# A change to a kernel

A Trainium2 kernel in Tile. Each change is traced through the code before it is run; then its result is given, and at the end why.

## The inputs

From the reference program:

~~~python
D_MODEL = 1024
BATCH = 1
SEQ = 1024
DEPTH = 1
GRID_W = 64
CTX_LEN = 256
DA_HEAD_DIM = 64
DA_V_DIM = 2 * DA_HEAD_DIM
DA_WIDTH = D_MODEL // 2
DA_HEADS = DA_WIDTH // DA_V_DIM
QK_COLS = DA_HEADS * DA_HEAD_DIM
SG_CHUNK = 128
SG_GROUP_DIM = 128
SG_WIDTH = D_MODEL - DA_WIDTH
SG_GROUPS = SG_WIDTH // SG_GROUP_DIM
MIX_WIDTH = DA_WIDTH + SG_WIDTH
KV_LO = 2 * QK_COLS
KV_HI = 4 * QK_COLS + DA_WIDTH
IN_COLS = KV_HI + 2 * SG_WIDTH
Q_BLOCK = 128
ROPE_THETA = 10000.0
MOE_GROUPS = 4
MOE_EXPERTS_PER_GROUP = 8
N_EXPERTS = MOE_GROUPS * MOE_EXPERTS_PER_GROUP
MOE_TOP_K = 2
D_EXPERT = D_MODEL
MOE_BLOCK = 128
EPS = 1e-5
DEEPNORM_ALPHA = (2.0 * DEPTH) ** 0.25
DEEPNORM_BETA = (8.0 * DEPTH) ** -0.25
kernel_name = 'hybrid_diffattn_sgmlp_hmoe_dit_block'
~~~

The reference program's inputs, by name, type and shape:

~~~text
x: float32 [1, 1024, 1024]
c: float32 [1, 1024]
ctx: float32 [1, 256, 1024]
c_ctx: float32 [1024]
w_mod: float32 [1, 1024, 6144]
b_mod: float32 [1, 6144]
w_in: float32 [1, 1024, 2560]
lam_q1: float32 [1, 64]
lam_k1: float32 [1, 64]
lam_q2: float32 [1, 64]
lam_k2: float32 [1, 64]
subln_g: float32 [1, 128]
sg_ln_g: float32 [1, 512]
sg_ln_b: float32 [1, 512]
sg_w: float32 [1, 4, 128, 128]
sg_b: float32 [1, 4, 128]
w_out: float32 [1, 1024, 1024]
ln1_g: float32 [1, 1024]
ln1_b: float32 [1, 1024]
router_group_w: float32 [1, 1024, 4]
router_group_b: float32 [1, 4]
router_expert_w: float32 [1, 1024, 32]
router_expert_b: float32 [1, 32]
exp_w_gate: float32 [1, 32, 1024, 1024]
exp_w_up: float32 [1, 32, 1024, 1024]
exp_w_down: float32 [1, 32, 1024, 1024]
ln2_g: float32 [1, 1024]
ln2_b: float32 [1, 1024]
~~~

## The kernel

This version passes the check below. Parts that the changes do not touch are left out, as marked.

~~~python
import math
from contextlib import ExitStack
import numpy as np
import concourse.bass as bass
import concourse.tile as tile
from concourse import mybir
from concourse._compat import with_exitstack
F32 = mybir.dt.float32
F32R = mybir.dt.float32r
BF = mybir.dt.bfloat16
I32 = mybir.dt.int32
U32 = mybir.dt.uint32
AF = mybir.ActivationFunctionType
OP = mybir.AluOpType
AX = mybir.AxisListType
P = 128
D = 1024
KT = D // P
L = 1024
LC = 256
LK = L + LC
NT = L // P
NKT = LK // P
H = 4
NE = 32
NG = 4
EPG = 8
TCUT = 832
WB = 4, 9, 9
LA, LB = 3, 2
TCUT6 = 512
NGP = 8
EPS = 1e-5
ALPHA = 2.0 ** 0.25
# ... lines 35 to 40 stand in the diff
def hybrid_block_kernel(ctx, tc, x, c, cx, c_ctx, w_mod, b_mod, w_in, lam_q1, lam_k1, lam_q2,
                        lam_k2, subln_g, sg_ln_g, sg_ln_b, sg_w, sg_b, w_out, ln1_g, ln1_b,
                        rg_w, rg_b, re_w, re_b, ew_gate, ew_up, ew_down, ln2_g, ln2_b,
                        rope_cos, rope_sin, out, dbg=None):
    nc = tc.nc
    SB = lambda st, name, side=None: st.enter_context(
        tc.tile_pool(name=name, bufs=1, reuse_waits="tile", **({"side": side} if side else {})))
    PS = lambda st, name, side=None: st.enter_context(
        tc.tile_pool(name=name, bufs=1, reuse_waits="tile", space=bass.MemoryType.PSUM,
                     **({"side": side} if side else {})))
    dram = ctx.enter_context(tc.tile_pool(name="dram", bufs=1, space=bass.MemoryType.DRAM))
    sg_d = dram.tile([4, P, L], F32, name="sg_d")
    v_d = dram.tile([NKT, P, HALF], F32, name="v_d")
    const = SB(ctx, "const")
    ident = const.tile([P, P], F32, name="ident")
    ones = const.tile([P, P], F32, name="ones")
    lam_s = const.tile([P, 2], F32, name="lam_s")
    nlam = const.tile([P, 1], F32, name="nlam")
    eps_t = const.tile([P, 1], F32, name="eps")
    jp = const.tile([P, P], I32, name="jp")
    nc.gpsimd.iota(jp, pattern=[[1, P]], base=0, channel_multiplier=-1)
    nc.vector.tensor_scalar(ident, jp, 0.0, None, op0=OP.is_equal)
    nc.vector.memset(ones, 1.0)
    nc.vector.memset(eps_t, EPS)
    gemm = ExitStack()
    hp = SB(gemm, "hT")
    hH = hp.tile([P, KT, L], F32R, name="hH")
    hL = hp.tile([P, KT, L], F32R, name="hL")
    psg = PS(gemm, "psg")
    bank = lambda: psg.tile([P, HALF], F32, name="bank", tag="bank", bufs=8)
    st = ExitStack()
    wp = SB(st, "wqk")
    xst = ExitStack()
    xp = SB(xst, "xload")
    mod = ExitStack()
# ... lines 76 to 82 left out
    nc.scalar.activation(sc32[:, :, 0:2], sc_raw, AF.Silu)
    nc.scalar.copy(scT, sc32[:, :, 0:2])
    bm = sp.tile([P, HALF], F32, name="bm")
    nc.gpsimd.memset(bm, 0.0)
    for n in range(4):
        nc.scalar.dma_start(bm[32 * n:32 * n + 2], row_bcast(b_mod[0, n * HALF:(n + 1) * HALF], 2))
    xt = {}
    def load_x(i):
        xt[i] = xp.tile([P, D], F32, name=f"xt{i}", tag="xt", bufs=4)
        src = x[0, i * P:(i + 1) * P, :] if i < NT else cx[0, (i - NT) * P:(i - NT + 1) * P, :]
        nc.sync.dma_start(xt[i], src)
# ... lines 94 to 104 left out
    raw = sp.tile([P, KT, HALF], F32, name="raw")
    def xT_bank(tiles, k):
        b = bank()
        for n, i in enumerate(tiles):
            nc.tensor.transpose(b[:, n * P:(n + 1) * P], xt[i][:, k * P:(k + 1) * P], ident)
# ... lines 110 to 116 left out
    for k in range(KT):
        b = xT_bank(range(4), k)
        (nc.vector.tensor_copy if k % 2 else nc.scalar.copy)(raw[:, k, :], b)
    mb = bank()
    for k in range(KT):
        w = wm.pop(k)
        for n in range(4):
            nc.tensor.matmul(mb[32 * n:32 * n + 32], sc32[:, k], w[:, n * HALF:(n + 1) * HALF],
# ... lines 125 to 127 left out
    for j in range(4):
        nc.tensor.transpose(mt[:, j * P:(j + 1) * P], bm[:, j * P:(j + 1) * P], ident)
    mtv = mt.rearrange("p (j s h v) -> p s h j v", j=4, s=2, h=2)
    nc.vector.tensor_copy(shT.rearrange("p (h j) v -> p h j v", h=2), mtv[:, 0, :, :, 0:2])
    nc.vector.tensor_scalar(scp.rearrange("p (h j) v -> p h j v", h=2), mtv[:, 1, :, :, 0:2], 1.0, None, op0=OP.add)
    for k in range(KT):
        f = full(HALF)
        if k % 2:
            nc.scalar.activation(f, raw[:, k, :], AF.Identity, bias=shT[:, k, 0:1], scale=scp[:, k, 0:1])
        else:
            nc.vector.tensor_scalar(f, raw[:, k, :], scp[:, k, 0:1], shT[:, k, 0:1], op0=OP.mult, op1=OP.add)
        nc.scalar.copy(hH[:, k, 0:HALF], f)
        nc.vector.tensor_sub(hL[:, k, 0:HALF], f, hH[:, k, 0:HALF])
    mod.close()
    att = ExitStack()
    kqv = SB(att, "kqv", "right")
    room = lambda name, dt: kqv.tile([P, L], dt, name=name, tag="raw", bufs=12)
    QR, KS = {}, {}
    for p in range(2):
        for j in range(2):
            QR[j, p] = room("qr", F32)
        for h in (2 * p, 2 * p + 1):
            for j in range(2):
                KS[j, h] = room("ks", F32R)
    KC = kqv.tile([P, 2, H, LC], F32R, name="kc", tag="kc", bufs=1)
    ctxp = ExitStack()
# ... lines 154 to 156 left out
    def modulate_rest(tiles, dH, dL, v, k):
        b = xT_bank(tiles, k)
        n = len(tiles) * P
        f = full(HALF)
        if k % 2:
            nc.vector.tensor_scalar(f[:, :n], b[:, :n], scp[:, k, v:v + 1], shT[:, k, v:v + 1], op0=OP.mult, op1=OP.add)
        else:
            nc.scalar.activation(f[:, :n], b[:, :n], AF.Identity, bias=shT[:, k, v:v + 1], scale=scp[:, k, v:v + 1])
        nc.scalar.copy(dH, f[:, :n])
        nc.vector.tensor_sub(dL, f[:, :n], dH)
    qk = ExitStack()
    rp = SB(qk, "rope", "right")
    cosT = rp.tile([P, L], F32, name="cosT")
    sinT = rp.tile([P, L], F32, name="sinT")
    def split_wblk(w):
        wh = wp.tile([P, KT, P], F32R, name="wh", tag="wh", bufs=2)
        wl = wp.tile([P, KT, P], F32R, name="wl", tag="wl", bufs=2)
        for k in range(0, KT, 4):
            nc.scalar.copy(wh[:, k:k + 4], w[:, k:k + 4])
# ... lines 176 to 183 left out
    def rope(b, T, dst):
# ... lines 185 to 190 left out
        if dst is None:
            dst = rp.tile([P, HALF], F32, name="rk", tag="rk", bufs=2)
# ... lines 193 to 211 left out
    md_d = dram.tile([4, D], F32, name="md_d")
    def mod_rows(m2p, qs):
        accs = []
        for q in qs:
            acc = m2p.tile([P, D], F32, name="macc", tag="macc", bufs=2)
# ... lines 217 to 225 left out
        for q, acc in zip(qs, accs):
# ... lines 227 to 233 left out
    rows = None
    for n, (kind, j, p) in enumerate(blocks):
# ... lines 236 to 262 left out
        if n == 0:
            xst.close()
            m2p = SB(xst, "mod2")
            rows = mod_rows(m2p, range(2))
        else:
            next(rows, None)
    for _ in rows:
# ... lines 270 to 303 left out
    rows = mod_rows(SB(m2st, "mod2b", "right"), range(2, 4))
# ... lines 305 to 423 left out
        pool, bufs = (ringW, 8) if k >= 4 else (kqv, 12)
# ... lines 425 to 436 left out
    def prep_ops(h):
        p, e = divmod(h, 2)
        QA[h] = ap_.tile([P, 2, L], F32R, name="QA", tag="QA", bufs=2)
        if e == 0:
            QB[p] = ap_.tile([P, 2, L], F32R, name="QB", tag="QB", bufs=2)
        rows, other = slice(e * 64, e * 64 + 64), slice(64 - e * 64, 128 - e * 64)
        def op(j, t):
            cols = slice(t * HALF, (t + 1) * HALF)
            src = QR[j, p][rows, cols]
            nc.scalar.activation(QA[h][rows, j, cols], src, AF.Copy, scale=0.125)
            nc.scalar.activation(QA[h][other, j, cols], src, AF.Copy, scale=0.125)
            nc.vector.scalar_tensor_tensor(QB[p][rows, j, cols], src, 0.125, QA[h][rows, j, cols],
                                           op0=OP.mult, op1=OP.subtract)
        return [lambda j=j, t=t: op(j, t) for t in range(2) for j in range(2)]
    todo = prep_ops(0)
    for _ in range(2):
        todo.pop(0)()
    V = ap_.tile([P, NKT, HALF], F32, name="V")
# ... lines 455 to 459 left out
    def scores(n, j):
        h, i = units[n]
        p, e = divmod(h, 2)
        rows = slice(e * 64, e * 64 + 64)
        s = pss.tile([P, 3 * HALF], F32, name="S", tag="S", bufs=2)
        q = slice(i * P, (i + 1) * P)
# ... lines 466 to 468 left out
        for a, kt in keys:
            nc.tensor.matmul(s[:, a:a + kt.shape[-1]], QB[p][rows, j, q], kt[rows], start=False, stop=True)
# ... lines 471 to 473 left out
        nc.vector.tensor_reduce(st_[:, j:j + 1], s[:, 0:LK], axis=AX.X, op=OP.max, negate=True)
        pr = ap_.tile([P, LK], F32, name=f"p{j}", tag=f"p{j}", bufs=3 - j)
        acc = s1t[:, h, i:i + 1] if j == 0 else st_[:, 2:3]
        EXP[n, j] = nc.scalar.activation(pr, s[:, 0:LK], AF.Exp, bias=st_[:, j:j + 1], accum_out=acc).ins
        PA[n, j] = pr
        if j == 1:
            nc.vector.reciprocal(st_[:, 3:4], st_[:, 2:3])
            nc.vector.scalar_tensor_tensor(st_[:, 4:5], st_[:, 3:4], nlam, s1t[:, h, i:i + 1], op0=OP.mult, op1=OP.mult)
            MIX[n] = nc.vector.scalar_tensor_tensor(PA[n, 0], pr, st_[:, 4:5], PA[n, 0], op0=OP.mult, op1=OP.add).ins
    def transp(n, *gs):
# ... lines 484 to 487 left out
        for g in gs:
            ks = range(4 * g, min(4 * g + 4, NKT))
            for m, k in enumerate(ks):
                nc.tensor.transpose(bkA[:, m], PA[n, 0][:, k * P:(k + 1) * P], ident)
            nc.scalar.copy(AT[n][:, ks[0]:ks[-1] + 1], bkA[:, 0:len(ks)])
    OP_ = {}
    def av(n, half):
# ... lines 495 to 497 left out
        if half == 0:
            OP_[n] = bkB[:, n % 4]
        for k in range(half * 5, half * 5 + 5):
            nc.tensor.matmul(OP_[n], AT[n][:, k], V[:, k, h * P:(h + 1) * P], start=k == 0, stop=k == NKT - 1)
        if half == 1:
            nc.scalar.copy(oS[h][:, i, :], OP_[n])
            sq = ap_.tile([P, P], F32, name="sq", tag="sq", bufs=2)
            nc.scalar.activation(sq, OP_[n], AF.Square, accum_out=ssq[i >= OB[1]][:, h, i - OB[i >= OB[1]]:i - OB[i >= OB[1]] + 1])
    def out_rms(n):
        st_ = s1t[:, :, OB[n]:OB[n + 1]]
        nc.vector.tensor_mul(st_, st_, st_)
        nc.vector.scalar_tensor_tensor(ssq[n], st_, EPS * P, ssq[n], op0=OP.mult, op1=OP.add)
# ... lines 510 to 513 left out
    def gate_fetch():
        G0["f"] = ap_.tile([P, 2, L], F32, name="QA", tag="QA", bufs=2)[:, 0, 0:HALF].rearrange("p (g t) -> p g t", g=4)
        nc.sync.dma_start(G0["f"], sg_d.rearrange("g c t -> c g t")[:, :, 0:P])
    def gate_split():
        e = ap_.tile([P, 2, L], F32R, name="QB", tag="QB", bufs=2)
        MH[0, 1] = [e[:, 1, t * HALF:(t + 1) * HALF].rearrange("p (g t) -> p g t", g=4) for t in range(2)]
        nc.scalar.copy(MH[0, 1][0], G0["f"])
        nc.vector.tensor_sub(MH[0, 1][1], G0["f"], MH[0, 1][0])
    MH, Y, R = {}, {}, {}
    def gate_mm(part):
        if part == 0:
            Y[0] = pso.tile([P, D], F32, name="y", tag="y", bufs=3)
        hi, lo = MH[0, 1]
        steps = [(k, lhs, rhs) for k in KORD[:4] for lhs, rhs in ((hi, WH[k]), (hi, WL[k]), (lo, WH[k]))]
        for n_, (k, lhs, rhs) in list(enumerate(steps))[4 * part:4 * part + 4]:
            for n in range(2):
                sl = slice(n * HALF, (n + 1) * HALF)
                nc.tensor.matmul(Y[0][:, sl], lhs[:, k % 4], rhs[:, sl], start=n_ == 0, stop=False)
    fetch_at = {4: 4, 6: 5, 8: 6, 14: 7, 15: 0, 16: 1, 22: 2, 24: 3}
    split_at = {6: 4, 8: 5, 14: 6, 15: 7, 16: 0, 22: 1, 24: 2, 26: 3}
    for n in range(NU + 3):
# ... lines 535 to 549 left out
        if 0 < n < NU:
            with tc.issue_after(EXP[n, 0]), tc.issue_after(MIX[n - 1]):
                if todo:
                    todo.pop(0)()
# ... lines 554 to 560 left out
            pst.close()
            pso = PS(pst, "pso")
        if n >= NU:
            gate_mm(n - NU)
    out_rms(1)
    ast.close()
    rout = ExitStack()
    post = SB(rout, "post", "right")
    LG = post.tile([P, NT, NGP + NE], F32, name="LG")
    g2b = post.tile([P, D], F32, name="g2b")
    POS1 = post.tile([P, NT, NE], F32, name="POS1")
    RH = post.tile([P, NT, NE, 5], BF, name="RH")
    RI = post.tile([P, NT, 2], BF, name="RI")
    slot1 = post.tile([P, P], F32, name="slot1")
    ovend = post.tile([P, NE], F32, name="ovend")
    ovst = post.tile([P, NE], F32, name="ovst")
    nov = post.tile([P, 1], I32, name="nov")
# ... lines 578 to 586 stand in the diff
        d = [(e - 1, "d", k) for k in range(KT)] if e else []
        if e < NE and e:
            seq = g[:4]
            for k in range(5):
                seq += [d[k]] + g[4 + 2 * k:6 + 2 * k]
            seq += g[14:] + d[5:]
# ... lines 593 to 598 stand in the diff
    NSLOT = len(slots)
# ... lines 600 to 611 stand in the diff
    pstp = PS(tpst, "pstp", "right")
    tpo = lambda: pstp.tile([P, 4, P], F32, name="tpo", tag="tpo", bufs=2)
    def mix_part(i, part):
        hi = lp.tile([P, 4, P], F32R, name="mh", tag="mh", bufs=4)
        lo = lp.tile([P, 4, P], F32R, name="ml", tag="ml", bufs=4)
        f = lp.tile([P, 4, P], F32, name="mf", tag="mf", bufs=3)
        if part:
            nc.sync.dma_start(f, sg_d.rearrange("g c t -> c g t")[:, :, i * P:(i + 1) * P])
            nc.scalar.copy(hi, f)
            nc.vector.tensor_sub(lo, f, hi)
        else:
            n = int(i >= OB[1])
            for h in range(H):
                nc.vector.tensor_scalar(f[:, h], oS[h][:, i], orms[n][:, h, i - OB[n]:i - OB[n] + 1], None, op0=OP.mult)
            b = tpo()
            for h in range(H):
                nc.tensor.transpose(b[:, h], f[:, h], ident)
            nc.scalar.activation(hi, b, AF.Copy, scale=sub)
            nc.vector.scalar_tensor_tensor(lo, b, sub, hi, op0=OP.mult, op1=OP.subtract)
        MH[i, part] = hi, lo
    def out_mm(i, part):
# ... lines 633 to 635 left out
        hi, lo = MH.pop((i, part))
        ks = KORD[:4] if part else KORD[4:]
        steps = [(k, lhs, rhs) for k in ks for lhs, rhs in ((hi, WH[k]), (hi, WL[k]), (lo, WH[k]))]
# ... lines 639 to 641 left out
        for (k, lhs, rhs), n in halves:
            sl = slice(n * HALF, (n + 1) * HALF)
            nc.tensor.matmul(y[:, sl], lhs[:, k % 4], rhs[:, sl], start=k == 4 and rhs is WH[k] and lhs is hi,
                             stop=k == 3 and lhs is lo)
    def ln_stats(pool, r, n):
        st_ = pool.tile([P, 2, 6], F32, name="bs", tag="bs", bufs=n)
        mv_ = pool.tile([P, 4], F32, name="mv_", tag="mv_", bufs=n)
        for m in range(2):
            nc.vector.bn_stats(st_[:, m], r[:, m * HALF:(m + 1) * HALF])
# ... lines 651 to 653 left out
        nc.vector.scalar_tensor_tensor(mv_[:, 3:4], mv_[:, 0:1], -1.0, mv_[:, 2:3], op0=OP.mult, op1=OP.mult)
# ... lines 655 to 666 left out
    for n, a in enumerate((ln1_g[0], ln1_b[0], md_d[2], md_d[1])):
        nc.sync.dma_start(ab8[:, n], a.rearrange("(k p) -> k p", p=P))
    nc.vector.scalar_tensor_tensor(ab8[:, 0], ab8[:, 2], 1.0, ab8[:, 0], op0=OP.add, op1=OP.mult)
    nc.vector.scalar_tensor_tensor(ab8[:, 1], ab8[:, 2], 1.0, ab8[:, 1], op0=OP.add, op1=OP.mult)
    nc.vector.tensor_add(ab8[:, 1], ab8[:, 1], ab8[:, 3])
    b = tpo()
    for n in range(2):
        nc.tensor.transpose(b[:, 0, n * KT:(n + 1) * KT], ab8[:, n], ident[0:KT, 0:KT])
# ... lines 675 to 681 left out
    for n, w in enumerate((rw2, rwb)):
        nc.vector.tensor_mul(w, rw, abT[:, n, :, None].to_broadcast([P, KT, NL]))
        nc.vector.tensor_reduce(rsum[:, n], w.rearrange("p k e -> p e k"), axis=AX.X, op=OP.add)
    rb = lp.tile([P, 2, NGP + NE], F32, name="rb")
    nc.gpsimd.memset(rb, -3e38)
    nc.sync.dma_start(rb[:, 1, 0:NG], row_bcast(rg_b[0]))
    nc.sync.dma_start(rb[:, 1, NGP:], row_bcast(re_b[0]))
# ... lines 689 to 691 left out
    nc.vector.tensor_copy(rb[:, 0], bsum[:, 0:NGP + NE])
    nc.vector.tensor_add(rb[:, 1], bsum[:, NGP + NE:], rb[:, 1])
# ... lines 694 to 696 left out
    nc.sync.dma_start(ga, row_bcast(ln1_g[0]))
    nc.sync.dma_start(ba, row_bcast(ln1_b[0]))
    nc.sync.dma_start(SC2, row_bcast(md_d[2]))
    nc.sync.dma_start(SH2, row_bcast(md_d[1]))
# ... lines 701 to 704 left out
    nc.vector.scalar_tensor_tensor(SC2, SC2, 1.0, ga, op0=OP.add, op1=OP.mult)
    nc.vector.tensor_scalar(ga, ga, ALPHA, None, op0=OP.mult)
    nc.vector.tensor_scalar(ba, ba, ALPHA, None, op0=OP.mult)
    nc.sync.dma_start(g2b, row_bcast(md_d[3]))
# ... lines 709 to 714 left out
    def residual(i):
        R[i] = X1.pop(i)
        y = Y.pop(i)
        for sl in (slice(0, HALF), slice(HALF, D)) if i == NT - 1 else (slice(0, D),):
            RES[i] = nc.vector.scalar_tensor_tensor(R[i][:, sl], R[i][:, sl], ALPHA, y[:, sl], op0=OP.mult, op1=OP.add)
    def logits(i):
        r = R[i]
        tT = lp.tile([P, KT, P], F32, name="tT", tag="tT", bufs=2)
        for g in range(2):
            b = tpo()
            for m in range(4):
                nc.tensor.transpose(b[:, m], r[:, (4 * g + m) * P:(4 * g + m + 1) * P], ident)
            nc.scalar.copy(tT[:, 4 * g:4 * g + 4], b)
# ... lines 728 to 732 left out
    def norm1(i):
# ... lines 734 to 738 left out
        for eng, sl in ((nc.vector, slice(0, cut)), (nc.gpsimd, slice(cut, D))):
# ... lines 740 to 743 left out
        if i == NT - 1:
            for _ in range(LB):
                load_chunk(LATE.pop(0))
        nc.gpsimd.tensor_mul(r, r, ga)
        nc.gpsimd.tensor_add(r, r, ba)
        (nc.gpsimd if i < NT - 1 else nc.sync).dma_start(f_d[i * P:(i + 1) * P, :], r)
    def finish(i):
        residual(i)
        lg = logits(i)
        mv_ = MV[i] = ln_stats(lp, R[i], 2)
        off = lp.tile([P, NGP + NE], F32, name="off", tag="off", bufs=2)
        nc.vector.scalar_tensor_tensor(off, rb[:, 0], mv_[:, 3:4], rb[:, 1], op0=OP.mult, op1=OP.add)
        nc.vector.scalar_tensor_tensor(LG[:, i], lg, mv_[:, 2:3], off, op0=OP.mult, op1=OP.add)
    nc.gpsimd.iota(slot1, pattern=[[1, P]], base=1, channel_multiplier=0, allow_small_or_imprecise_dtypes=True)
    nc.gpsimd.iota(iotae, pattern=[[1, NE]], base=0, channel_multiplier=0, allow_small_or_imprecise_dtypes=True)
    gid = lp.tile([P, NG, EPG], F32, name="gid")
    nc.gpsimd.iota(gid, pattern=[[1, NG], [0, EPG]], base=0, channel_multiplier=0, allow_small_or_imprecise_dtypes=True)
    pcol = lp.tile([P, 1], F32, name="pcol")
    nc.gpsimd.iota(pcol, pattern=[[0, 1]], base=0, channel_multiplier=1, allow_small_or_imprecise_dtypes=True)
    before = post.tile([P, P], BF, name="before")
    nc.vector.tensor_scalar(before, jp, 0.0, None, op0=OP.is_gt)
    nc.vector.memset(onesb, 1.0)
    for i in range(NT):
        nc.gpsimd.memset(RH[:, i, :, 0], float(P * (i - NE)))
        nc.gpsimd.memset(RI[:, i, 0:1], float(P * (i - NE)))
    nc.vector.tensor_copy(RH[:, :, :, 1], pcol[:, :, None].to_broadcast([P, NT, NE]))
# ... lines 770 to 777 stand in the diff
        em = post.tile([P, NE], F32, name="em", tag="em", bufs=2)
        nc.vector.max(GX[:, i], LG[:, i, 0:NGP])
        nc.vector.max_index(ix, GX[:, i], LG[:, i, 0:NGP])
        nc.vector.tensor_copy(xf[:, 0:1], ix[:, 0:1])
        nc.vector.tensor_scalar(em, gid.rearrange("p g e -> p (g e)"), xf[:, 0:1], -1e30, op0=OP.not_equal, op1=OP.mult)
        nc.vector.tensor_add(em, em, LG[:, i, NGP:])
        nc.vector.max(EX[:, i], em)
        nc.vector.max_index(ix, EX[:, i], em)
        nc.vector.tensor_copy(xf[:, 1:3], ix[:, 0:2])
        nc.vector.tensor_scalar(A1[:, i], iotae, xf[:, 1:2], None, op0=OP.is_equal)
        nc.vector.tensor_scalar(A2[:, i], iotae, xf[:, 2:3], None, op0=OP.is_equal)
        nc.vector.tensor_add(Ab[:, i], A1[:, i], A2[:, i])
    def weights():
        gd, gs, e2, w1, w2 = (post.tile([P, NT, n], F32, name=a) for a, n in
                              (("gd", NG), ("gs", 1), ("e2", 1), ("w1", 1), ("w2", 1)))
        bc = lambda t_, n: t_.to_broadcast([P, NT, n])
        nc.vector.tensor_sub(gd, LG[:, :, 0:NG], bc(GX[:, :, 0:1], NG))
        nc.scalar.activation(gd, gd, AF.Exp)
        nc.vector.tensor_sub(e2, EX[:, :, 1:2], EX[:, :, 0:1])
        nc.scalar.activation(e2, e2, AF.Exp)
        nc.vector.tensor_reduce(gs, gd, axis=AX.X, op=OP.add)
        nc.vector.scalar_tensor_tensor(w1, e2, 1.0, gs, op0=OP.add, op1=OP.mult)
        nc.vector.reciprocal(w1, w1)
        nc.vector.tensor_mul(w2, w1, e2)
        nc.vector.tensor_mul(A1, A1, bc(w1, NE))
        nc.vector.tensor_mul(A2, A2, bc(w2, NE))
        nc.vector.tensor_add(A1, A1, A2)
        for n in range(3):
            nc.vector.tensor_copy(RH[:, :, :, 2 + n], A1)
            if n < 2:
                nc.vector.tensor_sub(A1, A1, RH[:, :, :, 2 + n])
    EARLY = NT - 2
    for n in range(3):
        load_x1(n)
# ... lines 812 to 817 stand in the diff
        else:
            nxt = None
        out_mm(i, part)
        if nxt:
            mix_part(*nxt)
        if not part:
            load_x1(i + 3)
            if i == NT - 2:
                for j in range(waves[1], waves[-2]):
                    load_chunk(j)
            if i == NT - 1:
                for _ in range(LA):
                    load_chunk(LATE.pop(0))
            finish(i)
            norm1(i)
# ... lines 833 to 852 stand in the diff
    for a in XE:
        nc.gpsimd.memset(a, 0.0)
    lst.close()
# ... lines 856 to 907 stand in the diff
            sl = slice(4 * g, 4 * g + 4)
            for m in range(4):
# ... lines 910 to 941 stand in the diff
            b = tpb()
            sl = slice(4 * g, 4 * g + 4)
            for m in range(4):
                nc.tensor.transpose(b[:, m], HID[e][:, (4 * g + m) * P:(4 * g + m + 1) * P], ident)
# ... lines 946 to 979 stand in the diff
        split_chunk(1)
# ... lines 981 to 1013 stand in the diff
            h_T(NE - 1)
    l2g, l2b = [mid.tile([P, D], F32, name="raw", tag="wor", bufs=2) for _ in range(2)]
    nc.sync.dma_start(l2g, row_bcast(ln2_g[0]))
    nc.sync.dma_start(l2b, row_bcast(ln2_b[0]))
    mst.close()
# ... lines 1019 to 1025 stand in the diff
        em_ = op_.tile([P, NE], F32, name="em_")
# ... lines 1027 to 1040 stand in the diff
        nc.vector.tensor_reduce(pc, pw, axis=AX.X, op=OP.add)
        nc.vector.tensor_scalar(pc, pc, sm[:, 1:2], None, op0=OP.subtract)
        rw_ = op_.tile([P, NT, 5, NE], F32, name="rw_")
        rh_ = op_.tile([P, NT, 5], F32, name="rh_")
        rhb = op_.tile([P, NT, 5], BF, name="rhb")
        for i in range(NT):
            nc.vector.tensor_mul(rw_[:, i], RH[:, i].rearrange("p e c -> p c e"), em_[:, None, :].to_broadcast([P, 5, NE]))
        nc.vector.tensor_reduce(rh_, rw_, axis=AX.X, op=OP.add)
        nc.vector.tensor_copy(rhb, rh_)
        oh_ = op_.tile([P, NT, P], BF, name="oh_")
        nc.vector.tensor_tensor(oh_, pc[:, :, None].to_broadcast([P, NT, P]),
                                slot1[:, None, :].to_broadcast([P, NT, P]), op=OP.is_equal)
# ... lines 1053 to 1059 stand in the diff
            hi = op_.tile([P, KT, P], F32R, name=tag + "h")
            lo = op_.tile([P, KT, P], F32R, name=tag + "l")
            for g in range(2):
                b = pov.tile([P, 4, P], F32, name="otp", tag="otp", bufs=1)
                sl = slice(4 * g, 4 * g + 4)
                for m in range(4):
                    nc.tensor.transpose(b[:, m], srct[:, (4 * g + m) * P:(4 * g + m + 1) * P], ident)
                nc.scalar.copy(hi[:, sl], b)
                nc.vector.tensor_sub(lo[:, sl], b, hi[:, sl])
            return hi, lo
        def product(w, mh, ml, name):
            acc = pov.tile([P, D], F32, name=name)
            for k in range(KT):
                r = op_.tile([P, D], F32, name="orw", tag="orw", bufs=4)
                nc.sync.dma_start(r, w[0, bass.ds(er, 1), k * P:(k + 1) * P, :].rearrange("o p e -> (o p) e"))
                hi = op_.tile([P, D], F32R, name="ohi", tag="ohi", bufs=2)
                lo = op_.tile([P, D], F32R, name="olo", tag="olo", bufs=2)
                nc.scalar.copy(hi, r)
                nc.vector.tensor_sub(lo, r, hi)
                for lhs, rhs, first, last in ((mh, hi, True, False), (mh, lo, False, False), (ml, hi, False, True)):
                    for n in range(2):
                        sl = slice(n * HALF, (n + 1) * HALF)
                        nc.tensor.matmul(acc[:, sl], lhs[:, k], rhs[:, sl], start=first and k == 0, stop=last and k == KT - 1)
            return acc
        xh, xl = halves(oxe, "ox")
        ag = product(ew_gate, xh, xl, "oag")
        au = product(ew_up, xh, xl, "oau")
        hs = op_.tile([P, D], F32, name="ohs")
        nc.scalar.activation(hs, ag, AF.Silu)
        hid = op_.tile([P, D], F32, name="ohid")
        nc.vector.tensor_mul(hid, hs, au)
        hh, hl = halves(hid, "oh")
        ad = product(ew_down, hh, hl, "oad")
        ys = op_.tile([P, D], F32, name="oys")
        nc.vector.scalar_tensor_tensor(ys, ad, wv_, g2b, op0=OP.mult, op1=OP.mult)
        add_rows(ys, idx)
        nc.vector.tensor_scalar(bcnt, bcnt, 1.0, None, op0=OP.add)
    ost.close()
    tst = ExitStack()
    tp_ = SB(tst, "tail")
    rr = []
    for i in range(NT):
        rr.append(tp_.tile([P, D], F32, name=f"f{i}"))
        nc.sync.dma_start(rr[i], f_d[i * P:(i + 1) * P, :])
# ... lines 1104 to 1119 left out
def _rope_tables():
    half, width, theta = 16, 64, np.float32(10000.0)
    inv = theta ** (-np.arange(half, dtype=np.float32) / np.float32(half))
    pos = np.arange(L)
    row, col = (pos // width).astype(np.float32), (pos % width).astype(np.float32)
    d = np.arange(P) % (4 * half)
    ang = np.where((d < 2 * half)[:, None], row[None, :] * inv[d % half][:, None], col[None, :] * inv[d % half][:, None])
    sign = np.where(d % (2 * half) < half, -1.0, 1.0).astype(np.float32)
    ang = ang.astype(np.float32)
    return np.cos(ang), np.sin(ang) * sign[:, None]
def kernel(**inputs):
# ... lines 1131 to 1134 left out
    for name in _INS:
        a = np.ascontiguousarray(inputs[name])
        arrays[f"in_{name}_dram"] = a
        args.append(nc.dram_tensor(f"in_{name}_dram", a.shape, mybir.dt.from_np(a.dtype), kind="ExternalInput").ap())
    for name, a in zip(("rope_cos", "rope_sin"), _rope_tables()):
        a = np.ascontiguousarray(a, dtype=np.float32)
        arrays[f"{name}_dram"] = a
        args.append(nc.dram_tensor(f"{name}_dram", a.shape, F32, kind="ExternalInput").ap())
    args.append(nc.dram_tensor("out_0_dram", (1, L, D), F32, kind="ExternalOutput").ap())
# ... lines 1144 to 1147 left out
~~~

## The check

Each version is built for the chip and then run in the instruction-level simulator with its race detector on. The run must end, and the outputs must be finite and agree with the reference within bounds. A version can fail by a data race, a semaphore race, a deadlock, NaN or inf, wrong values, a read of memory that it has not written, or a refusal by the build. The simulator fills memory that was never written with NaN and refuses most reads of bytes that still belong to an earlier tile. Tile gives a tile its slot at its first write; tiles of one tag take their slots in the order in which the code first writes them, while other ready work may be reordered; a deadlock over slots is found when the kernel is built. The race detector takes semaphore waits and drains, with what follows from them, as order. Queue order serves between TensorE's matmuls and transposes, except in the row-tile case below; on another engine it does not order a compute instruction's write after an earlier compute instruction's read, whatever the distance. It also counts as data races, when nothing orders them, two engines on one PSUM bank and 32-partition quadrant, reads included; two matmuls from different row tiles of one tiling mode into one bank and quadrant; and two Pool instructions in which different Q7 cores both read or both write the same 16 partitions, the cores being counted from each operand's start partition. A wait on an engine's compute instruction covers its earlier compute instructions. Most reads of SBUF or PSUM bytes last written under another tensor's name are refused, padding included.

## Change 1, to the kernel above

~~~diff
--- before.py
+++ after.py
@@ -35,6 +35,8 @@
 LAM_INIT = 0.8 - 0.6
 HALF = 512
 RINGA = 5
+NBIG = 18
+SMALL = 64
 def row_bcast(ap, n=P):
     return bass.AP(tensor=ap.tensor, offset=ap.offset, ap=[[0, n]] + [list(a) for a in ap.ap])
 @with_exitstack
@@ -578,9 +580,25 @@
     iotae = post.tile([P, NE], F32, name="iotae")
     bcnt = post.tile([P, 1], F32, name="bcnt")
     onesb = post.tile([P, P], BF, name="onesb")
+    identb = post.tile([P, NE], BF, name="identb")
     Ab = post.tile([P, NT, NE], BF, name="Ab")
+    POS0 = post.tile([P, NT], F32, name="POS0")
+    kb = post.tile([P, NE], F32, name="kb")
+    rkrow = post.tile([P, NE], F32, name="rkrow")
+    prow = post.tile([P, NE], F32, name="prow")
+    pint = post.tile([P, NE], I32, name="pint")
+    half = post.tile([P, 1], F32, name="half")
     t_d = dram.tile([L, D], F32, name="t_d")
     f_d = dram.tile([L, D], F32, name="f_d")
+    turns = [(0, False), (NBIG, True), (NBIG + 1, True)]
+    big, small = list(range(1, NBIG)), list(range(NBIG + 2, NE))
+    nb, ns, done = len(big), len(small), 0
+    for n in range(nb + ns):
+        if (n + 1) * ns // (nb + ns) > done:
+            turns.append((small[done], True))
+            done += 1
+        else:
+            turns.append((big[n - done], False))
     stream = []
     for e in range(NE + 1):
         g = [(e, m, k) for k in range(KT) for m in "gu"] if e < NE else []
@@ -593,6 +611,9 @@
             stream += seq
         else:
             stream += g + d
+    loads = [j for j, c in enumerate(stream) if c[0] == 0] + [j for j, c in enumerate(stream) if c[0]]
+    turn_of = {j: n for n, j in enumerate(loads)}
+    KNOWN = sum(c[0] == 0 for c in stream)
     rings = [(kqv, "raw", 4), (mid, "wor", 2), (mid, "g1b", 1), (mid, "o0", 2), (mid, "o1", 2),
              (ringW, "raw", 8), (kqv, "raw", 8)]
     slots = [r for r in rings for _ in range(r[2])]
@@ -600,12 +621,21 @@
     waves = [sum(r[2] for r in rings[:n]) for n in range(len(rings) + 1)]
     rawc = {}
     src = {"g": ew_gate, "u": ew_up, "d": ew_down}
-    def load_chunk(j):
-        if j < len(stream):
+    EXPERT = {}
+    def load_chunk(n):
+        if n < len(stream):
+            j = loads[n]
             e, m, k = stream[j]
-            pool, tag, bufs = slots[j % NSLOT]
+            pool, tag, bufs = slots[n % NSLOT]
             rawc[j] = pool.tile([P, D], F32, name="raw", tag=tag, bufs=12 if pool is kqv else bufs)
-            nc.sync.dma_start(rawc[j], src[m][0, e, k * P:(k + 1) * P, :])
+            rows = slice(k * P, (k + 1) * P)
+            if e == 0:
+                nc.sync.dma_start(rawc[j], src[m][0, 0, rows, :])
+                return
+            if e not in EXPERT:
+                r = turns[e][0]
+                EXPERT[e] = nc.sync.value_load(pint[0:1, r:r + 1], min_val=0, max_val=NE - 1)
+            nc.sync.dma_start(rawc[j], src[m][0, bass.ds(EXPERT[e], 1), rows, :].rearrange("o p e -> (o p) e"))
     lst = ExitStack()
     lp = SB(lst, "ln1")
     tpst = ExitStack()
@@ -770,8 +800,12 @@
     nc.vector.tensor_copy(RI[:, :, 1:2], pcol[:, :, None].to_broadcast([P, NT, 1]))
     GX = post.tile([P, NT, 8], F32, name="GX")
     EX = post.tile([P, NT, 8], F32, name="EX")
-    A1 = post.tile([P, NT, NE], F32, name="A1")
-    A2 = post.tile([P, NT, NE], F32, name="A2")
+    A12 = post.tile([P, 2, NT, NE], F32, name="A12")
+    A1, A2 = A12[:, 0], A12[:, 1]
+    nc.gpsimd.iota(kb, pattern=[[-1, NE]], base=NE - 1, channel_multiplier=0, allow_small_or_imprecise_dtypes=True)
+    nc.gpsimd.memset(kb[:, 0:1], float(1 << 20))
+    nc.vector.tensor_copy(identb, ident[:, 0:NE])
+    nc.vector.tensor_scalar(half, pcol, float(SMALL), None, op0=OP.is_ge)
     def route(i):
         ix = post.tile([P, 8], U32, name="ix", tag="ix", bufs=2)
         xf = post.tile([P, 4], F32, name="xf", tag="xf", bufs=2)
@@ -812,6 +846,7 @@
     for j in range(waves[1]):
         load_chunk(j)
     LATE = list(range(waves[-2], NSLOT))
+    assert waves[-2] + LA + LB <= KNOWN
     for n, (i, part) in enumerate(seq):
         if n + 4 < len(seq):
             nxt = seq[n + 4]
@@ -833,20 +868,18 @@
             route(i)
     tpst.close()
     pst.close()
-    for j in LATE:
-        load_chunk(j)
     psr_st = ExitStack()
     psr = PS(psr_st, "psr")
     for n, (a, b_) in enumerate(((0, EARLY), (EARLY, NT))):
-        pos = psr.tile([P, b_ - a, NE], F32, name=f"pos{n}")
+        pos = psr.tile([P, b_ - a, 1], F32, name=f"pos{n}")
         for i in range(a):
-            nc.tensor.matmul(pos, onesb, Ab[:, i:i + 1].to_broadcast([P, b_ - a, NE]), start=i == 0, stop=False)
+            nc.tensor.matmul(pos, onesb, Ab[:, i:i + 1, 0:1].to_broadcast([P, b_ - a, 1]), start=i == 0, stop=False)
         for i in range(a, b_):
-            nc.tensor.matmul(pos[:, i - a], before, Ab[:, i], start=i == 0, stop=i == b_ - 1)
+            nc.tensor.matmul(pos[:, i - a], before, Ab[:, i, 0:1], start=i == 0, stop=i == b_ - 1)
             if i + 1 < b_:
-                nc.tensor.matmul(pos[:, i + 1 - a:], onesb, Ab[:, i:i + 1].to_broadcast([P, b_ - 1 - i, NE]),
+                nc.tensor.matmul(pos[:, i + 1 - a:], onesb, Ab[:, i:i + 1, 0:1].to_broadcast([P, b_ - 1 - i, 1]),
                                  start=False, stop=False)
-        nc.vector.scalar_tensor_tensor(POS1[:, a:b_], pos, 1.0, Ab[:, a:b_], op0=OP.add, op1=OP.mult)
+        nc.vector.scalar_tensor_tensor(POS0[:, a:b_], pos[:, :, 0], 1.0, Ab[:, a:b_, 0], op0=OP.add, op1=OP.mult)
     psr_st.close()
     XE2 = kqv.tile([P, 2, D], F32, name="xe", tag="kc", bufs=1)
     XE = [XE2[:, i] for i in range(2)]
@@ -856,52 +889,80 @@
     mst = ExitStack()
     mp = SB(mst, "moe")
     psm = PS(mst, "psm")
+    slot2 = mp.tile([P, P], F32, name="slot2")
+    enum = mp.tile([NE, P], BF, name="enum")
+    g2h = mp.tile([P, HALF], F32, name="g2h")
+    nc.gpsimd.iota(slot2, pattern=[[0, 2], [1, SMALL]], base=1, channel_multiplier=0, allow_small_or_imprecise_dtypes=True)
+    nc.gpsimd.iota(enum, pattern=[[0, P]], base=0, channel_multiplier=1, allow_small_or_imprecise_dtypes=True)
+    for n in range(2):
+        nc.gpsimd.dma_start(g2h[n * SMALL:(n + 1) * SMALL], row_bcast(md_d[3, n * HALF:(n + 1) * HALF], SMALL))
     tpb = lambda: psm.tile([P, 4, P], F32, name="tpm", tag="tpm", bufs=2)
     IDX, WV, XH, XL = {}, {}, {}, {}
     SPLIT = {}
     OOB = float(P * NE)
-    def onehot(e, parts=((0, NT),)):
+    def onehot(e):
         oh = mp.tile([P, NT, P], BF, name="oh", tag="oh", bufs=2)
-        for a, b_ in parts:
-            nc.vector.tensor_tensor(oh[:, a:b_], POS1[:, a:b_, e:e + 1].to_broadcast([P, b_ - a, P]),
+        r, small_ = turns[e]
+        nc.vector.tensor_tensor(oh, POS1[:, :, r:r + 1].to_broadcast([P, NT, P]),
+                                (slot2 if small_ else slot1)[:, None, :].to_broadcast([P, NT, P]), op=OP.is_equal)
+        return oh
+    def onehot0():
+        oh = mp.tile([P, NT, P], BF, name="oh", tag="oh", bufs=2)
+        for a, b_ in ((0, EARLY), (EARLY, NT)):
+            nc.vector.tensor_tensor(oh[:, a:b_], POS0[:, a:b_, None].to_broadcast([P, b_ - a, P]),
                                     slot1[:, None, :].to_broadcast([P, b_ - a, P]), op=OP.is_equal)
         return oh
     LASTIDX = [None]
-    def slot_rows(pool, tv, n):
+    def slot_rows(pool, tv, n, small_=False):
         ts = pool.tile([P, 2], F32, name="ts", tag="ts", bufs=n)
         tf = pool.tile([P, 1], F32, name="tf", tag="tf", bufs=n)
         idx = pool.tile([P, 1], I32, name="idx", tag="idx", bufs=8 * n)
         nc.vector.tensor_copy(ts, tv)
         nc.vector.scalar_tensor_tensor(tf, ts[:, 0:1], OOB, ts[:, 1:2], op0=OP.add, op1=OP.add)
         LASTIDX[0] = nc.vector.tensor_copy(idx, tf)
-        return idx
+        if not small_:
+            return idx, idx
+        idh = pool.tile([P, 1], I32, name="idh", tag="idh", bufs=8 * n)
+        nc.vector.scalar_tensor_tensor(idh, tf, 2.0, half, op0=OP.mult, op1=OP.add)
+        return idx, idh
     def slot_weights(pool, tv, n):
         tw = pool.tile([P, 3], F32, name="tw", tag="tw", bufs=n)
         wv = pool.tile([P, 1], F32, name="wv", tag="wv", bufs=8 * n)
         nc.vector.tensor_copy(tw, tv)
         nc.vector.scalar_tensor_tensor(wv, tw[:, 0:1], tw[:, 1:2], tw[:, 2:3], op0=OP.add, op1=OP.add)
         return wv
-    def fetch(dst, idx):
+    def fetch(dst, idx, n=P):
         nc.gpsimd.indirect_dma_start(
             out=dst, out_offset=None, in_=t_d[:, :],
-            in_offset=bass.IndirectOffsetOnAxis(ap=idx[:, 0:1], axis=0), bounds_check=L - 1, oob_is_err=False)
-    def add_rows(ys, idx):
+            in_offset=bass.IndirectOffsetOnAxis(ap=idx[0:n, 0:1], axis=0), bounds_check=L - 1, oob_is_err=False)
+    def add_rows(ys, idx, parts=1):
         nc.gpsimd.indirect_dma_start(
-            out=f_d[:, :], out_offset=bass.IndirectOffsetOnAxis(ap=idx[:, 0:1], axis=0),
-            in_=ys, in_offset=None, bounds_check=L - 1, oob_is_err=False, compute_op=OP.add)
+            out=f_d.rearrange("l (h e) -> (l h) e", h=parts),
+            out_offset=bass.IndirectOffsetOnAxis(ap=idx[:, 0:1], axis=0),
+            in_=ys, in_offset=None, bounds_check=L * parts - 1, oob_is_err=False, compute_op=OP.add)
     def look_up(oh, cols):
         tv = tpb()[:, 0, 0:cols[0].shape[-1]]
         for i in range(NT):
             nc.tensor.matmul(tv, oh[:, i], cols[i], start=i == 0, stop=i == NT - 1)
         return tv
     def table(e, oh):
-        tv = look_up(oh, [RH[:, i, e] for i in range(NT)])
-        IDX[e] = slot_rows(mp, tv[:, 0:2], 2)
+        r, small_ = turns[e]
+        tv = look_up(oh, [RH[:, i, r] for i in range(NT)])
+        IDX[e] = slot_rows(mp, tv[:, 0:2], 2, small_)
         WV[e] = slot_weights(mp, tv[:, 2:5], 2)
     def gather(e):
-        fetch(XE[e % 2], IDX[e])
+        n = SMALL if turns[e][1] else P
+        fetch(XE[e % 2][0:n], IDX[e][0], n)
     def x_T(e):
-        XH[e] = mp.tile([P, KT, P], F32R, name="xh", tag="xh", bufs=2)
+        xh = mp.tile([P, KT, P], F32R, name="xh", tag="xh", bufs=2) if not turns[e][1] else None
+        if xh is None:
+            XH[e] = mp.tile([P, KT, SMALL], F32, name="xf", tag="xh", bufs=2)
+            b = tpb().rearrange("p a (h t) -> p (a h) t", h=2)
+            for k in range(KT):
+                nc.tensor.transpose(b[:, k], XE[e % 2][0:SMALL, k * P:(k + 1) * P], ident[0:SMALL, 0:SMALL])
+            nc.scalar.copy(XH[e], b)
+            return
+        XH[e] = xh
         XL[e] = mp.tile([P, KT, P], F32R, name="xl", tag="xl", bufs=2)
         for g in range(2):
             b = tpb()
@@ -910,32 +971,49 @@
                 nc.tensor.transpose(b[:, m], XE[e % 2][:, (4 * g + m) * P:(4 * g + m + 1) * P], ident)
             nc.scalar.copy(XH[e][:, sl], b)
             nc.vector.tensor_sub(XL[e][:, sl], b, XH[e][:, sl])
+    FREED, NEXT = set(), [0]
+    def room_free(j):
+        FREED.add(turn_of[j])
+        while NEXT[0] in FREED:
+            load_chunk(NEXT[0] + NSLOT)
+            NEXT[0] += 1
     def split_chunk(j):
-        if j >= len(stream):
+        if j >= len(stream) or turns[stream[j][0]][1]:
             return
         r = rawc.pop(j)
         hi = mp.tile([P, D], F32R, name="chi", tag="chi", bufs=4)
         lo = mp.tile([P, D], F32R, name="clo", tag="clo", bufs=4)
         nc.scalar.copy(hi, r)
-        if j % 5 == 4:
-            nc.gpsimd.tensor_sub(lo, r, hi)
-        else:
-            nc.vector.tensor_sub(lo, r, hi)
+        nc.vector.tensor_sub(lo, r, hi)
         SPLIT[j] = (hi, lo)
-        load_chunk(j + NSLOT)
+        room_free(j)
     def chunk_mm(j, acc, mh, ml, k):
         hi, lo = SPLIT.pop(j)
         for lhs, rhs, first, last in ((mh, hi, True, False), (mh, lo, False, False), (ml, hi, False, True)):
             for n in range(2):
                 sl = slice(n * HALF, (n + 1) * HALF)
                 nc.tensor.matmul(acc[:, sl], lhs[:, k], rhs[:, sl], start=first and k == 0, stop=last and k == KT - 1)
+    def chunk_small(j, acc, lhs, k):
+        r = rawc.pop(j)
+        for n in range(2):
+            nc.tensor.matmul(acc[n * SMALL:(n + 1) * SMALL, 0:HALF], lhs, r[:, n * HALF:(n + 1) * HALF],
+                             start=k == 0, stop=k == KT - 1)
+        room_free(j)
     ACC = {}
     HH, HL, HID = {}, {}, {}
     def act_mul(e):
-        HID[e] = mp.tile([P, D], F32, name="hid", tag="hid", bufs=1)
-        nc.scalar.activation(HID[e], ACC["g"], AF.Silu)
-        nc.vector.tensor_mul(HID[e], HID[e], ACC["u"])
+        n = HALF if turns[e][1] else D
+        HID[e] = mp.tile([P, D], F32, name="hid", tag="hid", bufs=1)[:, 0:n]
+        nc.scalar.activation(HID[e], ACC["g"][:, 0:n], AF.Silu)
+        nc.vector.tensor_mul(HID[e], HID[e], ACC["u"][:, 0:n])
     def h_T(e):
+        if turns[e][1]:
+            HH[e] = mp.tile([P, 4, 2, SMALL], F32, name="hf", tag="hh", bufs=1)
+            b = tpb()
+            for m in range(4):
+                nc.tensor.transpose(b[:, m], HID[e][:, m * P:(m + 1) * P], ident)
+            nc.scalar.copy(HH[e].rearrange("p m h t -> p m (h t)"), b)
+            return
         HH[e] = mp.tile([P, KT, P], F32R, name="hh", tag="hh", bufs=1)
         HL[e] = mp.tile([P, KT, P], F32R, name="hl", tag="hl", bufs=1)
         for g in range(2):
@@ -946,34 +1024,81 @@
             nc.scalar.copy(HH[e][:, sl], b)
             nc.vector.tensor_sub(HL[e][:, sl], b, HH[e][:, sl])
     def y_out(e):
-        ys = mp.tile([P, D], F32, name="ys", tag="ys", bufs=2)
-        nc.vector.scalar_tensor_tensor(ys, ACC["d"], WV[e], g2b, op0=OP.mult, op1=OP.mult)
-        add_rows(ys, IDX[e])
+        small_ = turns[e][1]
+        n = HALF if small_ else D
+        ys = mp.tile([P, D], F32, name="ys", tag="ys", bufs=1)[:, 0:n]
+        nc.vector.scalar_tensor_tensor(ys, ACC["d"][:, 0:n], WV[e], g2h if small_ else g2b, op0=OP.mult, op1=OP.mult)
+        add_rows(ys, IDX[e][1], 2 if small_ else 1)
+    def rank_experts():
+        b = tpb()
+        cnt = b[:, 0, 0:NE]
+        for i in range(NT):
+            nc.tensor.matmul(cnt, onesb, Ab[:, i, :], start=i == 0, stop=i == NT - 1)
+        key = mp.tile([P, NE], F32, name="key", tag="key", bufs=1)
+        kd = mp.tile([NE, NE], F32, name="kd", tag="kd", bufs=1)
+        kc = mp.tile([NE, 2], F32, name="kcol", tag="kcol", bufs=1)
+        rb = mp.tile([NE, P], BF, name="rkb", tag="rkb", bufs=1)
+        ob = mp.tile([NE, NE], BF, name="rko", tag="rko", bufs=1)
+        nc.vector.scalar_tensor_tensor(key, cnt, float(NE), kb, op0=OP.mult, op1=OP.add)
+        nc.vector.tensor_mul(kd, key[0:NE], ident[0:NE, 0:NE])
+        nc.vector.tensor_reduce(kc[:, 0:1], kd, axis=AX.X, op=OP.add)
+        nc.vector.tensor_scalar(kd, key[0:NE], kc[:, 0:1], None, op0=OP.is_gt)
+        nc.vector.tensor_reduce(kc[:, 1:2], kd, axis=AX.X, op=OP.add)
+        nc.vector.tensor_scalar(ob, iotae[0:NE], kc[:, 1:2], None, op0=OP.is_equal)
+        nc.vector.tensor_scalar(rb, onesb[0:NE], kc[:, 1:2], None, op0=OP.mult)
+        perm, rk = b[:, 1, 0:NE], b[:, 2, 0:NE]
+        nc.tensor.matmul(perm, enum, ob, start=True, stop=True)
+        nc.vector.tensor_copy(pint, perm)
+        nc.tensor.matmul(rk, rb, identb[0:NE], start=True, stop=True)
+        nc.vector.tensor_copy(rkrow, rk)
+        nc.vector.tensor_copy(prow, pint)
+    def by_rank():
+        w = mp.tile([P, 2 * NT, NE], F32, name="a12w", tag="hid", bufs=1)
+        rk = mp.tile([P, 2 * NT], F32, name="rk12", tag="rk12", bufs=1)
+        a = A12.rearrange("p c i e -> p (c i) e")
+        nc.vector.tensor_mul(w, a, rkrow[:, None, :].to_broadcast([P, 2 * NT, NE]))
+        nc.vector.tensor_reduce(rk, w, axis=AX.X, op=OP.add)
+        nc.vector.tensor_tensor(a, rk[:, :, None].to_broadcast([P, 2 * NT, NE]),
+                                iotae[:, None, :].to_broadcast([P, 2 * NT, NE]), op=OP.is_equal)
+        nc.vector.tensor_add(Ab, A1, A2)
+    def places():
+        pos = tpb().rearrange("p a q -> p (a q)")[:, 0:NT * NE].rearrange("p (i e) -> p i e", i=NT)
+        for i in range(NT):
+            nc.tensor.matmul(pos[:, i], before, Ab[:, i], start=i == 0, stop=i == NT - 1)
+            if i + 1 < NT:
+                nc.tensor.matmul(pos[:, i + 1:], onesb, Ab[:, i:i + 1].to_broadcast([P, NT - 1 - i, NE]),
+                                 start=False, stop=False)
+        nc.vector.scalar_tensor_tensor(POS1, pos, 1.0, Ab, op0=OP.add, op1=OP.mult)
     def overflow_table():
         cnt = tpb()[:, 0, 0:NE]
         for i in range(NT):
             nc.tensor.matmul(cnt, onesb, Ab[:, i, :], start=i == 0, stop=i == NT - 1)
-        full_at = post.tile([P, NT - 1], F32, name="full_at")
-        nc.gpsimd.iota(full_at, pattern=[[P, NT - 1]], base=P, channel_multiplier=0, allow_small_or_imprecise_dtypes=True)
-        cns = post.tile([P, NE], F32, name="cns")
-        nc.vector.tensor_copy(cns, cnt)
-        more = post.tile([P, NE, NT - 1], F32, name="more")
-        nc.vector.tensor_tensor(more, cns[:, :, None].to_broadcast([P, NE, NT - 1]),
-                                full_at[:, None, :].to_broadcast([P, NE, NT - 1]), op=OP.is_gt)
-        nblk = post.tile([P, NE], F32, name="nblk")
+        full_at = mp.tile([P, NT], F32, name="full_at")
+        nc.gpsimd.iota(full_at, pattern=[[P, NT]], base=0, channel_multiplier=0, allow_small_or_imprecise_dtypes=True)
+        room = mp.tile([P, NE], F32, name="room")
+        nc.gpsimd.memset(room, float(P))
+        nc.gpsimd.memset(room[:, NBIG:], float(SMALL))
+        cns = mp.tile([P, NE], F32, name="cns")
+        nc.vector.tensor_sub(cns, cnt, room)
+        more = mp.tile([P, NE, NT], F32, name="more", tag="ys", bufs=1)
+        nc.vector.tensor_tensor(more, cns[:, :, None].to_broadcast([P, NE, NT]),
+                                full_at[:, None, :].to_broadcast([P, NE, NT]), op=OP.is_gt)
+        nblk = mp.tile([P, NE], F32, name="nblk")
         nc.vector.tensor_reduce(nblk, more, axis=AX.X, op=OP.add)
-        none = post.tile([P, NE], F32, name="none")
+        none = mp.tile([P, NE], F32, name="none")
         nc.vector.memset(none, 0.0)
         nc.vector.tensor_tensor_scan(ovend, nblk, none, 0.0, op0=OP.add, op1=OP.add)
         nc.vector.tensor_sub(ovst, ovend, nblk)
+        nc.vector.scalar_tensor_tensor(ovst, ovst, float(P), room, op0=OP.mult, op1=OP.subtract)
         nc.vector.tensor_copy(nov, ovend[:, NE - 1:NE])
         nc.vector.memset(bcnt, 0.0)
-    first = []
-    for e in range(2):
-        with tc.issue_after(LASTIDX[0].ins) if e else ExitStack():
-            first.append(onehot(e, ((0, EARLY), (EARLY, NT))))
-        IDX[e] = slot_rows(mp, look_up(first[e], [RI[:, i] for i in range(NT)]), 2)
-        gather(e)
+    first = onehot0()
+    IDX[0] = slot_rows(mp, look_up(first, [RI[:, i] for i in range(NT)]), 2)
+    gather(0)
+    with tc.issue_after(LASTIDX[0].ins):
+        rank_experts()
+    for j in LATE:
+        load_chunk(j)
     x_T(0)
     with tc.issue_after(LASTIDX[0].ins):
         split_chunk(0)
@@ -981,33 +1106,42 @@
     oh = None
     for j, (e, m, k) in enumerate(stream):
         split_chunk(j + 2)
+        small_ = turns[e][1]
         if k == 0:
             ACC[m] = psm.tile([P, D], F32, name="acc" + m)
-        if m == "d":
+        if small_:
+            chunk_small(j, ACC[m], HH[e][:, k % 4, k // 4] if m == "d" else XH[e][:, k], k)
+        elif m == "d":
             chunk_mm(j, ACC[m], HH[e], HL[e], k)
         else:
             chunk_mm(j, ACC[m], XH[e], XL[e], k)
         if m == "u":
             if k == 0 and e:
                 h_T(e - 1)
-            if (e, k) == (0, 0):
-                with tc.issue_after(LASTIDX[0].ins):
+            if e == 0:
+                if k == 0:
+                    by_rank()
+                if k == 1:
+                    places()
+                if k == 2:
                     weights()
-                for i in range(2):
-                    WV[i] = slot_weights(mp, look_up(first[i], [RH[:, n, i, 2:5] for n in range(NT)]), 2)
+                    WV[0] = slot_weights(mp, look_up(first, [RH[:, n, 0, 2:5] for n in range(NT)]), 2)
+                if k == 3:
+                    oh = onehot(1)
+                if k == 4:
+                    table(1, oh)
+                    gather(1)
             if (e, k) == (1, 5):
                 overflow_table()
-            if k == 1 and e + 2 < NE:
-                oh = onehot(e + 2)
-            if k == 3 and e + 2 < NE:
-                table(e + 2, oh)
-                gather(e + 2)
+            if k == 1 and 0 < e < NE - 1:
+                oh = onehot(e + 1)
+            if k == 3 and 0 < e < NE - 1:
+                table(e + 1, oh)
+                gather(e + 1)
             if k == 6 and e + 1 < NE:
                 x_T(e + 1)
             if k == 7:
                 act_mul(e)
-                if e == NE - 1:
-                    pass
         if m == "d" and k == KT - 1:
             y_out(e)
         if m == "d" and k == KT - 1 and e == NE - 2:
@@ -1019,7 +1153,7 @@
     ost = ExitStack()
     op_ = SB(ost, "over")
     pov = PS(ost, "pov")
-    n_over = nc.values_load(nov[0:1, 0:1], min_val=0, max_val=2 * L // P - 1)
+    n_over = nc.values_load(nov[0:1, 0:1], min_val=0, max_val=2 * L // P + NE)
     oxe = op_.tile([P, D], F32, name="oxe")
     nc.gpsimd.memset(oxe, 0.0)
     with tc.For_i(0, n_over, 1):
@@ -1027,14 +1161,14 @@
         sm = op_.tile([P, 4], F32, name="sm")
         nc.vector.tensor_scalar(em_, ovend, bcnt[:, 0:1], None, op0=OP.is_le)
         nc.vector.tensor_reduce(sm[:, 0:1], em_, axis=AX.X, op=OP.add)
+        nc.vector.tensor_scalar(em_, iotae, sm[:, 0:1], None, op0=OP.is_equal)
+        emv = op_.tile([P, 2, NE], F32, name="emv")
+        nc.vector.tensor_mul(emv[:, 0], em_, ovst)
+        nc.vector.tensor_mul(emv[:, 1], em_, prow)
+        nc.vector.tensor_reduce(sm[:, 1:3], emv, axis=AX.X, op=OP.add)
         ei = op_.tile([P, 1], I32, name="ei")
-        nc.vector.tensor_copy(ei, sm[:, 0:1])
-        nc.vector.tensor_scalar(em_, iotae, sm[:, 0:1], None, op0=OP.is_equal)
-        emv = op_.tile([P, NE], F32, name="emv")
-        nc.vector.tensor_mul(emv, em_, ovst)
-        nc.vector.tensor_reduce(sm[:, 1:2], emv, axis=AX.X, op=OP.add)
-        nc.vector.tensor_sub(sm[:, 1:2], bcnt, sm[:, 1:2])
-        nc.vector.tensor_scalar(sm[:, 1:2], sm[:, 1:2], 1.0, float(P), op0=OP.add, op1=OP.mult)
+        nc.vector.tensor_copy(ei, sm[:, 2:3])
+        nc.vector.scalar_tensor_tensor(sm[:, 1:2], bcnt, float(P), sm[:, 1:2], op0=OP.mult, op1=OP.subtract)
         pw = op_.tile([P, NT, NE], F32, name="pw")
         pc = op_.tile([P, NT], F32, name="pc")
         nc.vector.tensor_mul(pw, POS1, em_[:, None, :].to_broadcast([P, NT, NE]))
@@ -1053,7 +1187,7 @@
         tv = pov.tile([P, 5], F32, name="tv")
         for i in range(NT):
             nc.tensor.matmul(tv, oh_[:, i], rhb[:, i], start=i == 0, stop=i == NT - 1)
-        idx, wv_ = slot_rows(op_, tv[:, 0:2], 1), slot_weights(op_, tv[:, 2:5], 1)
+        (idx, _), wv_ = slot_rows(op_, tv[:, 0:2], 1), slot_weights(op_, tv[:, 2:5], 1)
         fetch(oxe, idx)
         er = nc.sync.value_load(ei[0:1, 0:1], min_val=0, max_val=NE - 1)
         def halves(srct, tag):
~~~

### Trace

**Step 1, the hunks in order.**
- Constants NBIG 18 and SMALL 64.
- `post` tiles identb, POS0, kb, rkrow, prow, pint, half; the `turns` list.
- `loads`, `turn_of`, KNOWN; `load_chunk` takes a load number and reads an expert id from `pint`.
- A1 and A2 become views of A12; an assert on waves.
- LATE moves; the psr matmuls shrink to expert 0 and fill POS0.
- `mp` tiles slot2, enum, g2h; `onehot`, `slot_rows`, `fetch`, `add_rows`, `x_T`, `room_free`, `chunk_small`, `act_mul`, `h_T`, `y_out`.
- `rank_experts`, `by_rank`, `places`; the overflow table; the stream loop; the overflow loop.

**Step 2, turns.** The lists hold 17 big and 12 small, plus 3 fixed entries, so 32. At n=28, 29*12//29 = 12 > 11, so the last entry is small[11]; at n=27, 336//29 = 11, which is not above 11, so big[16] is taken. Every rank appears once.

**Step 3, load order.** NSLOT = 4+2+1+2+2+8+8 = 27 and waves[-2] = 19. KNOWN counts 16 gate/up and 8 down chunks of expert 0, so 24. The assert reads 19+3+2 <= 24 and holds. Loads 0..23 use the fixed address. Loads 24, 25, 26 are the first to read `pint`, and they come from `for j in LATE`, now after `rank_experts()`. `pint` is therefore written under its own name first.

**Step 4, can a chunk be needed before it is loaded?** `split_chunk` frees turns 0..15 of expert 0, which issues loads 27..42. The stream then uses g1 turns 24..27, d0 turn 16, g1 28 and 29, d0 17, and so on. g1 ends at 39, below 42. Turns 24..27 wait in FREED until 16..23 are freed, and NEXT then runs over them. Later load order equals stream order. A big chunk split at j+2 may be freed before a small one used at j; `while NEXT[0] in FREED` only delays the load by two or so. Load n+27 falls in the same ring as n, which has been read by then. No cycle forms.

**Step 5, expert 0's early positions.** For (0,6), i=0 starts the bank with `pos[:, 0]`; `pos[:, 1:]` then meets clear bits and overwrites, and later matmuls add. For (6,8), i=0..5 write both columns with start at i==0. Shapes are [P,1] and [P,b-a,1], matching `pos[:, :, 0]` and `Ab[:, a:b_, 0]`. kb[0] = 2^20 exceeds any 32*count+31 (at most 32799), so expert 0 keeps rank 0 and POS0 agrees with the later POS1 column 0.

**Step 6, rank_experts.** key = 32*cnt + 31-e has no ties. The diagonal product and reduction leave key[p] in kc[:,0]; `is_gt` counts the larger keys. ob[q,r] = (r == rank q), so enum.T @ ob is the expert id of rank r, and rb.T @ identb is the rank of e. Values up to 31 are exact in bf16. Do perm and rk, both with start=True in one bank, lose data? Only bits are cleared; cnt is finished and perm is a single matmul. K=32 operands all begin at partition 0, so they share a row tile. The copies from this bank and the rk matmul touch one tensor, whose same-bank pairs Tile serializes.

**Step 7, by_rank, places, weights.** Each one-hot row times rkrow sums to its rank, and A12 is rewritten as one-hots over rank; Ab follows. `places()` fits 256 fp32 in a bank and starts it once, so `pos[:, 1:]` overwrites clear bits. `weights()` comes after, so RH is by rank. RH columns 0 and 1 do not depend on the expert. `first` stays live until k==2; `onehot(1)` takes the second `oh` slot. POS1 is written at k==1, before `onehot(1)` at k==3. Tag `hid` is lent to a12w: 16*32 = 512 elements, released before act_mul(0).

**Step 8, small x path.** slot2 repeats 1..64 twice, so partitions t and 64+t carry the same token and weight. The fetch fills XE[0:64] from idx[0:64]. Eight transposes with the 64x64 identity write [128,64] pieces, exactly one bank. Stale XE rows are finite after `memset(a, 0.0)` and have weight 0.

**Step 9, chunk_small.** lhs is [128,64] F32 and r[:, half] is [128,512] F32; outputs are acc[0:64, 0:512] and acc[64:128, 0:512]. Do the two start=True matmuls in one bank clear each other? They write quadrants 0-1 and 2-3, and the Trainium skill's page on PSUM (Partial Sum Buffer) limits the clearing to the bank in the written quadrants. Both use all 128 rows, so no different row tiles meet. M=64 at partition 64 is a legal column tile.

**Step 10, small hidden and down path.** HID is [(h t), 512]; transpose m yields HH[c, m, h, t] = hid[t, 512h+128m+c]. Chunk k = 4h+m picks `[:, k % 4, k // 4]`, which is right. For every expert but the last, h_T(e) comes at (e+1, u, 0), before the first d after g[:4]. HID and HH, one buffer each, have been read by their next write. ACC uses 6 banks and tpm 2: eight.

**Step 11, output rows.** idh = 2*idx + half addresses the half rows of f_d; a miss gives 8192 or 8193, above bound 2047, and is skipped. Within a DMA every valid row is distinct. g2h[64:128] holds md_d[3, 512:], matching half 1. Do successive accumulating DMAs overlap? All name f_d as a whole, so Tile orders them. Of `ys`, only its buffer count falls to 1.

**Step 12, overflow.** cns = cnt - room; more counts cns > 0, 128, ..., 896, hence ceil(cns/128). ovst = 128*start - room, so 128*bcnt - ovst = room + 128*(b-start), the correct offset beyond the first block. Non-members give negative values and match nothing. `prow` gives the true expert id. Tag `ys` goes to `more` at (1,u,5); in the stream g[11] precedes d0[7], so y_out(0) comes later. The bound 48 covers the block total.

**Step 13, legality and space.** Vector inputs begin in quadrant 0, and none takes two PSUM tensors; Pool touches SBUF only, from partition 0, except the g2h DMA. `mp` gains about 0.5 + 0.25 + 2 + 0.5 KiB plus some small tiles and `ys` gives back 4 KiB; `post` grows under 1 KiB and sheds the overflow tiles. The least certain build points are the iota with pattern [2,64] into a flat [P,P] tile, the bf16 iota, and 31 `value_load` registers on the sync queue. Each value lives over only a few experts' chunks; register allocation is automatic. The `er` load in the passing loop has the same operand form.

**Step 14, weighing.** No step reached a failure. The riskiest new access is the sync read of `pint`, closed by `nc.vector.tensor_copy(pint, perm)` standing ahead of the LATE loads. What remains is a builder refusal over iota shape or registers. The forecast is that this version passes.

Verdict before the run: it passes the check (chance of passing: 77 in 100).

### Result

The version passed the check. It also gave the right result on a Trainium2 chip.

## Why change 1 passed

A near version read memory that it had not written, or went out of bounds:

~~~text
RuntimeError: Attempt to read data for sbuf tensor pint_4211 (id: 518) accessed memory that's potentially conflicting with
  - aT_4128 (line 489, id: 497)
~~~

From that version to this one:

~~~diff
--- before.py
+++ after.py
@@ -612,4 +612,7 @@
         else:
             stream += g + d
+    loads = [j for j, c in enumerate(stream) if c[0] == 0] + [j for j, c in enumerate(stream) if c[0]]
+    turn_of = {j: n for n, j in enumerate(loads)}
+    KNOWN = sum(c[0] == 0 for c in stream)
     rings = [(kqv, "raw", 4), (mid, "wor", 2), (mid, "g1b", 1), (mid, "o0", 2), (mid, "o1", 2),
              (ringW, "raw", 8), (kqv, "raw", 8)]
@@ -620,8 +623,9 @@
     src = {"g": ew_gate, "u": ew_up, "d": ew_down}
     EXPERT = {}
-    def load_chunk(j):
-        if j < len(stream):
+    def load_chunk(n):
+        if n < len(stream):
+            j = loads[n]
             e, m, k = stream[j]
-            pool, tag, bufs = slots[j % NSLOT]
+            pool, tag, bufs = slots[n % NSLOT]
             rawc[j] = pool.tile([P, D], F32, name="raw", tag=tag, bufs=12 if pool is kqv else bufs)
             rows = slice(k * P, (k + 1) * P)
@@ -843,4 +847,5 @@
         load_chunk(j)
     LATE = list(range(waves[-2], NSLOT))
+    assert waves[-2] + LA + LB <= KNOWN
     for n, (i, part) in enumerate(seq):
         if n + 4 < len(seq):
@@ -969,5 +974,5 @@
     FREED, NEXT = set(), [0]
     def room_free(j):
-        FREED.add(j)
+        FREED.add(turn_of[j])
         while NEXT[0] in FREED:
             load_chunk(NEXT[0] + NSLOT)
~~~

The easiest break is timing: expert ids reach `pint` only in `rank_experts()`, yet weight chunks are prefetched long before. The deciding rule is from the check and the message: most reads, this one of `pint` among them, may come only after the bytes are written under their own name.

In the near version `load_chunk(j)` followed stream order. Positions 0 to 15 are expert 0's gate and up chunks; 16 to 19 are already expert 1's. The rings sum to 4, 6, 7, 9, 11, 19, 27, so the wave at `i == NT - 2` runs to chunk 18. Chunks 16, 17 and 18 therefore reached expert 1, and the first of them made `value_load(pint[0:1, r:r + 1])` while the bytes still belonged to `aT_4128`, as the message says. That chunk 16 made the read is likely; the message names only `pint`.

Here `loads` puts expert 0's 16 + 8 = 24 chunks first, and `assert waves[-2] + LA + LB <= KNOWN` compares 19 + 3 + 2 with 24. Loads 24, 25 and 26 are what remains of `LATE`, issued after `rank_experts()` has written `pint`. `FREED.add(turn_of[j])` keeps reuse in load-turn order, and `slots[n % NSLOT]` gives each turn its ring.

The trace in hindsight. The forecast was right. Step 3 decided it: 19+3+2 against 24 known loads, the remaining three coming after `pint` is written; step 4 rightly followed the reordered frees. One slip, without effect: step 11 says of `ys` "only its buffer count falls to 1", but the tile is also cut by `[:, 0:n]`, and step 12 itself lends its tag to `more`. Step 13's doubts about the iota pattern into a flat tile, the bf16 iota and 31 loaded registers rested on a guess about the builder; the pass settles that all three are accepted. The chip result also supports the small path's two column halves in one bank.

To carry over. When a prefetched DMA address comes to depend on a value computed later, count how many loads are issued before that value is written, and check that the load order, slot choice and release bookkeeping all put the loads with fixed addresses first.
